# A change to a kernel

A Trainium2 kernel in Tile for eight cores. Each change is traced through the code before it is run; then its result is given, and at the end why.

## The reference

~~~python
import jax, jax.numpy as jnp
from jax import lax
import numpy as np
D_MODEL = 1024
BATCH = 1
SEQ = 1024
DEPTH = 1
D_RNN = D_MODEL
RG_HEADS = 4
RG_BLOCK = D_RNN // RG_HEADS
RG_C = 8.0
CONV4_WIDTH = 4
D_CONV = D_MODEL
CONV3_WIDTH = 3
D_FF = ((8 * D_MODEL + 3 * 256 - 1) // (3 * 256)) * 256
PLE_DIM = 256
EPS = 1e-6
IN_SPLITS = (D_RNN, D_RNN, D_CONV, D_CONV, D_CONV, D_MODEL, D_MODEL)
W_IN = sum(IN_SPLITS)
IN_OFFSETS = tuple(int(v) for v in np.cumsum(IN_SPLITS)[:-1])
kernel_name = "hybrid_rglru_shortconv_block"
def rmsnorm(x, g):
    xf = x.astype(jnp.float32)
    y = xf * lax.rsqrt(jnp.mean(xf * xf, axis=-1, keepdims=True) + EPS)
    return (y * g.astype(jnp.float32)).astype(x.dtype)
def causal_depthwise_conv(x, w):
    k_w = w.shape[0]
    t = x.shape[1]
    xp = jnp.pad(x, ((0, 0), (k_w - 1, 0), (0, 0)))
    y = xp[:, 0:t] * w[0]
    for k in range(1, k_w):
        y = y + xp[:, k:k + t] * w[k]
    return y
def block_diag_linear(x, w, b):
    bsz, t, _ = x.shape
    xh = x.reshape(bsz, t, RG_HEADS, RG_BLOCK)
    y = jnp.einsum("bthi,hij->bthj", xh, w) + b
    return y.reshape(bsz, t, RG_HEADS * RG_BLOCK)
def rg_lru(x, w_r, b_r, w_i, b_i, lam):
    r = jax.nn.sigmoid(block_diag_linear(x, w_r, b_r).astype(jnp.float32))
    i = jax.nn.sigmoid(block_diag_linear(x, w_i, b_i).astype(jnp.float32))
    log_a = -RG_C * r * jax.nn.softplus(-lam.astype(jnp.float32))
    a = jnp.exp(log_a)
    mult = jnp.sqrt(-jnp.expm1(2.0 * log_a))
    u = mult * (i * x.astype(jnp.float32))
    def step(h, au):
        a_t, u_t = au
        h = a_t * h + u_t
        return h, h
    h0 = jnp.zeros((x.shape[0], x.shape[2]), jnp.float32)
    _, hs = lax.scan(step, h0, (jnp.swapaxes(a, 0, 1), jnp.swapaxes(u, 0, 1)))
    return jnp.swapaxes(hs, 0, 1).astype(x.dtype)
def hybrid_layer(x, p_i, g_mix, w_in, conv4_w, conv4_b, w_rg_r, b_rg_r, w_rg_i, b_rg_i,
                 lru_lambda, conv3_w, w_out, g_ffn, w_gate_up, w_down, g_ple, w_ple_gate, w_ple):
    h = rmsnorm(x, g_mix)
    z = h @ w_in
    rnn_x, rnn_y, conv_b, conv_c, conv_x, gate_rnn, gate_conv = jnp.split(z, IN_OFFSETS, axis=-1)
    rnn_x = causal_depthwise_conv(rnn_x, conv4_w) + conv4_b
    y_rnn = jax.nn.gelu(rnn_y) * rg_lru(rnn_x, w_rg_r, b_rg_r, w_rg_i, b_rg_i, lru_lambda)
    y_conv = conv_b * causal_depthwise_conv(conv_c * conv_x, conv3_w)
    merged = jax.nn.sigmoid(gate_rnn) * y_rnn + jax.nn.sigmoid(gate_conv) * y_conv
    x = x + merged @ w_out
    h = rmsnorm(x, g_ffn)
    g, u = jnp.split(h @ w_gate_up, 2, axis=-1)
    x = x + (jax.nn.silu(g) * u) @ w_down
    gate = jax.nn.sigmoid(rmsnorm(x, g_ple) @ w_ple_gate)
    x = x + gate * (p_i @ w_ple)
    return x
def setup_float32(seed: int = 0) -> dict:
    key = jax.random.key(0)
    ks = jax.random.split(key, 20)
    def nrm(k, shape, fan_in):
        return jax.random.normal(k, shape, jnp.float32) * (fan_in ** -0.5)
    def gain(k, shape):
        return 1.0 + 0.05 * jax.random.normal(k, shape, jnp.float32)
    def bias(k, shape):
        return 0.02 * jax.random.normal(k, shape, jnp.float32)
    x = jax.random.normal(ks[0], (BATCH, SEQ, D_MODEL), jnp.float32)
    p = jax.random.normal(ks[1], (DEPTH, BATCH, SEQ, PLE_DIM), jnp.float32)
    g_mix = gain(ks[2], (DEPTH, D_MODEL))
    w_in = nrm(ks[3], (DEPTH, D_MODEL, W_IN), D_MODEL)
    conv4_w = nrm(ks[4], (DEPTH, CONV4_WIDTH, D_RNN), CONV4_WIDTH)
    conv4_b = bias(ks[5], (DEPTH, D_RNN))
    w_rg_r = nrm(ks[6], (DEPTH, RG_HEADS, RG_BLOCK, RG_BLOCK), RG_BLOCK)
    b_rg_r = bias(ks[7], (DEPTH, RG_HEADS, RG_BLOCK))
    w_rg_i = nrm(ks[8], (DEPTH, RG_HEADS, RG_BLOCK, RG_BLOCK), RG_BLOCK)
    b_rg_i = bias(ks[9], (DEPTH, RG_HEADS, RG_BLOCK))
    a_c = jax.random.uniform(ks[10], (DEPTH, D_RNN), jnp.float32, minval=0.9, maxval=0.999)
    a0 = a_c ** (1.0 / RG_C)
    lru_lambda = jnp.log(a0) - jnp.log1p(-a0)
    conv3_w = nrm(ks[11], (DEPTH, CONV3_WIDTH, D_CONV), CONV3_WIDTH)
    w_out = nrm(ks[12], (DEPTH, D_MODEL, D_MODEL), D_MODEL)
    g_ffn = gain(ks[13], (DEPTH, D_MODEL))
    w_gate_up = nrm(ks[14], (DEPTH, D_MODEL, 2 * D_FF), D_MODEL)
    w_down = nrm(ks[15], (DEPTH, D_FF, D_MODEL), D_FF)
    g_ple = gain(ks[16], (DEPTH, D_MODEL))
    w_ple_gate = nrm(ks[17], (DEPTH, D_MODEL, D_MODEL), D_MODEL)
    w_ple = nrm(ks[18], (DEPTH, PLE_DIM, D_MODEL), PLE_DIM)
    g_final = gain(ks[19], (D_MODEL,))
    return {"x": x, "p": p, "g_mix": g_mix, "w_in": w_in, "conv4_w": conv4_w,
            "conv4_b": conv4_b, "w_rg_r": w_rg_r, "b_rg_r": b_rg_r, "w_rg_i": w_rg_i,
            "b_rg_i": b_rg_i, "lru_lambda": lru_lambda, "conv3_w": conv3_w, "w_out": w_out,
            "g_ffn": g_ffn, "w_gate_up": w_gate_up, "w_down": w_down, "g_ple": g_ple,
            "w_ple_gate": w_ple_gate, "w_ple": w_ple, "g_final": g_final}
def reference_float32(x, p, g_mix, w_in, conv4_w, conv4_b, w_rg_r, b_rg_r, w_rg_i, b_rg_i,
              lru_lambda, conv3_w, w_out, g_ffn, w_gate_up, w_down, g_ple, w_ple_gate,
              w_ple, g_final):
    for i in range(DEPTH):
        x = hybrid_layer(x, p[i], g_mix[i], w_in[i], conv4_w[i], conv4_b[i], w_rg_r[i],
                         b_rg_r[i], w_rg_i[i], b_rg_i[i], lru_lambda[i], conv3_w[i], w_out[i],
                         g_ffn[i], w_gate_up[i], w_down[i], g_ple[i], w_ple_gate[i], w_ple[i])
    return rmsnorm(x, g_final)
_drawn_inputs = setup_float32
def setup_float32(seed=0):
    import zlib
    import numpy as np
    out = dict(_drawn_inputs(seed))
    spreads = {}
    factors = {'b_rg_r': 62.554, 'b_rg_i': 38.711, 'g_ple': 7.587}
    for name, (base, spread) in spreads.items():
        noise = np.random.default_rng([zlib.crc32(name.encode()), seed]).standard_normal(out[name].shape)
        drawn = base * np.exp(spread * noise) if base else spread * noise
        out[name] = __import__('jax').numpy.asarray(drawn.astype(out[name].dtype))
    for name, factor in factors.items():
        out[name] = (out[name] * factor).astype(out[name].dtype)
    return out
def setup_inputs():
    return {k: jnp.asarray(v).astype(jnp.bfloat16) for k, v in setup_float32(0).items()}
def reference(**inputs):
    out = reference_float32(**{k: v.astype(jnp.float32) for k, v in inputs.items()})
    return jax.tree.map(lambda v: v.astype(jnp.bfloat16), out)
~~~

## The kernel

This version passes the check below. Lines that stand in the diff are not repeated here, as marked.

~~~python
from contextlib import ExitStack
from concourse import mybir, bass
from concourse.masks import make_identity
from concourse.libnrt import PhysicalAddress, get_dma_mask_from_physical, logical_to_physical_core_id
from concourse.replica_groups import get_hbm_peer
BF = mybir.dt.bfloat16
F32 = mybir.dt.float32
ALU = mybir.AluOpType
ACT = mybir.ActivationFunctionType
ET = mybir.EngineType
EPS = 1e-6
GROUPS = [list(range(8))]
HALF = 512
TOK = 64
FFH = 1408
CHUNKS = ((0, 512), (512, 512), (1024, 384))
def input_shard_spec():
    own = ("core_a", "core_b", "hbm")
    return {
        "w_rg_r": (None, None, None, "hbm"),
        "w_rg_i": (None, None, None, "hbm"),
        "b_rg_r": (None, ("core_a", "core_b"), "hbm"),
        "b_rg_i": (None, ("core_a", "core_b"), "hbm"),
        "lru_lambda": (None, own),
        "conv3_w": (None, None, own),
        "conv4_w": (None, None, own),
        "conv4_b": (None, own),
    }
def kernel(tc, ins, outs):
    nc = tc.nc
    pe, act, dve, pool, sp = nc.tensor, nc.scalar, nc.vector, nc.gpsimd, nc.sync
    pid = sp.partition_id()
    oth = (pid // 2) * 2 + (pid + 1) % 2
    with ExitStack() as es:
        cpool = es.enter_context(tc.sbuf_pool(name="const", bufs=1))
        wpool = es.enter_context(tc.sbuf_pool(name="wts", bufs=1))
        spool = es.enter_context(tc.sbuf_pool(name="stream", bufs=2))
        psum = es.enter_context(tc.psum_pool(name="psum", bufs=1))
        es.enter_context(tc.manual_schedule(engines={ET.PE, ET.Activation, ET.SP, ET.DVE, ET.Pool}))
        def mm_tile(name):
# ... lines 41 to 46 stand in the diff
        dve.memset(rowsA[:], 0.0)
        rowsC = cpool.tile([16, 128], BF, name="rowsC")
        dve.memset(rowsC[:], 0.0)
        expo = cpool.tile([128, 2], F32, name="expo")
        dve.memset(expo[:], -0.5)
        mone = cpool.tile([128, 1], F32, name="mone")
# ... lines 53 to 60 stand in the diff
        p1 = ppool.enter_context(tc.sbuf_pool(name="p1", bufs=1))
        queue = []
        def ld(out, in_, limit=896 * 1024):
            q = sp.dma_start(out=out, in_=in_)
            ahead = 0
            for other, size in reversed(queue):
                if ahead + size > limit:
                    tc.add_manual_dep(
                        q.ins, other.ins.name,
                        mybir.DependencyInfo(mybir.DependencyClass.Sync, mybir.DependencyReason.DATA),
                        reason="bound the loads in flight")
                    break
                ahead += size
            size = 2
            for n in out.shape:
                size *= n
            queue.append((q, size))
        x_ap = ins["x"][0]
        xraw = {}
        def load_x(tt):
            xraw[tt] = p1.tile([128, 1024], BF, name=f"xraw{tt}", tag="xraw", bufs=4)
            ld(xraw[tt][:], x_ap[tt * 128:(tt + 1) * 128, :])
        load_x(0)
        act.dma_start(out=rowsA[0:8, :], in_=ins["g_mix"][0].rearrange("(k p) -> k p", p=128))
        act.dma_start(out=rowsA[8:9, :], in_=ins["lru_lambda"][:, :])
        for tt in range(1, 4):
            load_x(tt)
        pool.dma_start(out=rowsA[9:13, :], in_=ins["conv4_w"][0])
        pool.dma_start(out=rowsA[13:14, :], in_=ins["conv4_b"][:, :])
        pool.dma_start(out=rowsA[14:17, :], in_=ins["conv3_w"][0])
        pool.dma_start(out=rowsA[17:18, :], in_=ins["b_rg_r"][0])
        pool.dma_start(out=rowsA[18:19, :], in_=ins["b_rg_i"][0])
        win = {}
        w_in = ins["w_in"][0].rearrange("(k p) c -> p k c", p=128)
# ... lines 95 to 107 stand in the diff
        for gi, nm in enumerate(("w_rg_r", "w_rg_i")):
            flat = ins[nm][0].rearrange("h i j -> (h i) j")
            ld(wrg[:, gi, 0, :], flat[bass.ds(pid * 128, 128), :])
# ... lines 111 to 123 stand in the diff
        pr = cpool.tile([128, 256], BF, name="pr")
        for s in range(2):
            ld(pr[s * 64:(s + 1) * 64, :], ins["p"][0, 0][bass.ds(pid * TOK + s * HALF, TOK), :])
        wgu_v = ins["w_gate_up"][0].rearrange("(k p) c -> p k c", p=128)
        for off, ln in CHUNKS:
            for base in (0, FFH, 2 * FFH, 3 * FFH):
                for kh in range(4):
                    sl = slice(kh * 2, kh * 2 + 2)
                    ld(wgu[:, sl, base + off:base + off + ln], wgu_v[:, sl, base + off:base + off + ln])
        gfin = cpool.tile([128, 512], BF, name="gfin")
        for c in range(2):
            ld(gfin[c * 64:(c + 1) * 64, :], ins["g_final"][c * 512:(c + 1) * 512].partition_broadcast(64))
        xbuf = p1.tile([128, 3 + 1024], BF, name="xbuf")
        vbuf = p1.tile([128, 2 + 1024], BF, name="vbuf")
        for t, n in ((xbuf, 3), (vbuf, 2)):
            dve.memset(t[:, 0:n], 0.0)
        hzero = cpool.tile([128, 1], F32, name="hzero")
        dve.memset(hzero[:], 0.0)
        hprev = [hzero[:]]
        def ft(name):
            return p1.tile([128, 512], F32, name=name, tag="f", bufs=5)
        def bt(name):
            return p1.tile([128, 512], BF, name=name, tag="b", bufs=7)
        colsA = cpool.tile([128, 32], F32, name="colsA")
        colsC = cpool.tile([128, 16], F32, name="colsC")
        def columns(rows, cols, n):
            t = tp_tile("tpr", [128, n])
            pe.transpose(t[:], rows[:], ident[0:n, 0:n])
            dve.tensor_copy(cols[:], t[:])
        gmix = lambda k: colsA[:, k:k + 1]
        lam = colsA[:, 8:9]
        w4 = [colsA[:, 9 + i:10 + i] for i in range(4)]
# ... lines 156 to 161 stand in the diff
        l2 = cpool.tile([128, 4], F32, name="l2")
        cc = cpool.tile([128, 2], F32, name="cc")
        def decay():
            act.activation(lt[:, 1:2], lam, ACT.Abs)
            act.activation(lt[:, 2:3], lt[:, 1:2], ACT.Exp, scale=-1.0)
            pool.tensor_scalar(lt[:, 3:4], lt[:, 2:3], 1.0, None, op0=ALU.add)
            act.activation(lt[:, 4:5], lt[:, 3:4], ACT.Ln)
            pool.tensor_scalar(lt[:, 5:6], lt[:, 3:4], -1.0, 1e-30, op0=ALU.add, op1=ALU.max)
            pool.tensor_tensor(lt[:, 6:7], lt[:, 5:6], mone[:], op=ALU.pow)
            pool.tensor_tensor(l2[:, 0:1], lt[:, 4:5], lt[:, 6:7], op=ALU.mult)
            pool.tensor_scalar(l2[:, 1:2], lt[:, 3:4], 1.0, None, op0=ALU.is_equal)
            pool.tensor_tensor(l2[:, 0:1], l2[:, 0:1], l2[:, 1:2], op=ALU.add)
            pool.tensor_tensor(l2[:, 2:3], l2[:, 0:1], lt[:, 2:3], op=ALU.mult)
            pool.tensor_scalar(l2[:, 3:4], lam, -1.0, 0.0, op0=ALU.mult, op1=ALU.max)
# ... lines 176 to 227 stand in the diff
            b = xbuf
            a0 = ft("cva")
            dve.tensor_scalar(a0[:], b[:, lo:lo + 512], w4[0], b4, op0=ALU.mult, op1=ALU.add)
            for j in range(1, 4):
                a1 = ft("cvb") if j < 3 else p1.tile([128, 512], BF, name="xc", tag="xc", bufs=2)
                dve.scalar_tensor_tensor(a1[:], b[:, lo + j:lo + j + 512], w4[j], a0[:], op0=ALU.mult, op1=ALU.add)
                a0 = a1
            return a0
        def entered(buffers, stream, sems=1):
            c = tc.collective(replica_groups=GROUPS, shared_outs=buffers, sems=sems, stream=stream)
            co = c.__enter__()
            return c, co, co.sems
        mTs = {}
        scrap = cpool.tile([128, 1], F32, name="scrap")
        def preload(func):
# ... lines 243 to 251 stand in the diff
            for arm in tc.SwitchCoreId([ET.Pool], n=128):
                peer = get_hbm_peer(arm.pa)
# ... lines 254 to 264 stand in the diff
            s0 = p1.tile([128, 512], F32, name="s0", tag="s0", bufs=1)
            pool.tensor_scalar(s0[:], vbuf[:, lo:lo + 512], w3[0], None, op0=ALU.mult)
            s1 = p1.tile([128, 512], F32, name="s1", tag="s1", bufs=1)
            pool.tensor_scalar(s1[:], vbuf[:, lo + 1:lo + 513], w3[1], None, op0=ALU.mult)
            s2 = p1.tile([128, 512], F32, name="s2", tag="s2", bufs=1)
            pool.tensor_scalar(s2[:], vbuf[:, lo + 2:lo + 514], w3[2], None, op0=ALU.mult)
            pool.tensor_tensor(s2[:], s2[:], s1[:], op=ALU.add)
            pool.tensor_tensor(s2[:], s2[:], s0[:], op=ALU.add)
            hook("X3")
            mT = spool.tile([128, 8, TOK], BF, name="mT")
            cx, co, (rem,) = entered([mT[:]], f"a{h}")
            psY = block(h, "Y")
            G = bt("G")
# ... lines 278 to 285 stand in the diff
                pe.matmul(pr_[:], wrg[:, gi, 0, :], xcw[:], start=True, stop=False)
# ... lines 287 to 292 stand in the diff
            act.activation(a[:], tr[:], ACT.Exp, bias=cc[:, 0:1], scale=cc[:, 0:1])
            th = ft("th")
            act.activation(th[:], tr[:], ACT.Tanh, bias=cc[:, 1:2], scale=cc[:, 1:2])
            ti = bt("ti")
            act.activation(ti[:], pg[1][:], ACT.Tanh, bias=hb[:, 1:2], scale=0.5)
            hook("rg")
            a2 = ft("a2")
            dve.tensor_tensor(a2[:], a[:], a[:], op=ALU.mult)
            m2 = ft("m2")
            dve.scalar_tensor_tensor(m2[:], a2[:], 1.0, th[:], op0=ALU.add, op1=ALU.mult)
            mu = ft("mu")
            act.activation(mu[:], m2[:], ACT.Sqrt, scale=0.25)
            preload(ACT.Gelu_apprx_tanh)
            wi = ft("wi")
            dve.scalar_tensor_tensor(wi[:], ti[:], 1.0, xcw[:], op0=ALU.add, op1=ALU.mult)
            yc = bt("yc")
            dve.tensor_tensor(yc[:], s2[:], psB[:], op=ALU.mult)
            u = ft("u")
            dve.tensor_tensor(u[:], wi[:], mu[:], op=ALU.mult)
            hs = p1.tile([128, 512], F32, name="hs", tag="hs", bufs=1)
            dve.tensor_tensor_scan(hs[:], a[:], u[:], hprev[0], op0=ALU.mult, op1=ALU.add)
            if h == 0:
                hprev[0] = cpool.tile([128, 1], F32, name="hlast")[:]
                dve.tensor_copy(hprev[0], hs[:, 511:512])
            psR = block(h, "GR")
            tR = bt("tR")
            act.activation(tR[:], psR[:], ACT.Tanh, scale=0.5)
            hook("GR")
            psG = block(h, "GC")
            tG = bt("tG")
            act.activation(tG[:], psG[:], ACT.Tanh, scale=0.5)
            if h == 1:
                preload(ACT.Silu)
            gh = bt("gh")
            dve.tensor_tensor(gh[:], G[:], hs[:], op=ALU.mult)
            e1 = bt("e1")
            dve.scalar_tensor_tensor(e1[:], tR[:], 1.0, gh[:], op0=ALU.add, op1=ALU.mult)
            e2 = bt("e2")
            dve.scalar_tensor_tensor(e2[:], tG[:], 1.0, yc[:], op0=ALU.add, op1=ALU.mult)
            m = p1.tile([128, 512], BF, name="m", tag="m", bufs=2)
            dve.tensor_tensor(m[:], e1[:], e2[:], op=ALU.add)
            n = co.remote_dma_broadcast_einops(mT[:], m[:], remote_sem=rem,
                                               rearrange="R p (S t) -> S p R t", sizes=dict(S=8))
            co.wait_inc(rem, n, acquire=[mT[:]])
            cx.__exit__(None, None, None)
            mTs[h] = mT
        x1 = [spool.tile([128, 512], F32, name=f"x1_{s}", bufs=1) for s in range(2)]
# ... lines 340 to 371 stand in the diff
                pe.matmul(ps[0:64, :ln], lhsT, ra, start=(i == 0), stop=(i == n - 1))
                pe.matmul(ps[64:128, :ln], lhsT, rb, start=(i == 0), stop=(i == n - 1))
        sums = {}
        def w_out_stage(s):
            ps = mm_tile("pso")
# ... lines 377 to 383 stand in the diff
            hT = hTs[s]
            base = 2 * FFH * up + off
            ps = mm_tile("gu")
            colmm(ps, [(hT[:, k % 4, k // 4, :], wgu[:, k, base:base + ln],
                        wgu[:, k, base + FFH:base + FFH + ln]) for k in range(8)], ln)
            pss[s, ci, up] = ps
        def gu_act(s, ci):
            ln = CHUNKS[ci][1]
            sl = sls[ci % 2]
            act.activation(sl[:, :ln], pss[s, ci, 0][:, :ln], ACT.Silu, scale=r_[s])
            dve.scalar_tensor_tensor(avs[s, ci][:, :ln], pss[s, ci, 1][:, :ln], r_[s], sl[:, :ln],
                                     op0=ALU.mult, op1=ALU.mult)
        def gu_chunk(s, ci):
            gu_mm(s, ci, 0)
            gu_mm(s, ci, 1)
            gu_act(s, ci)
        def act_T(s, ci):
            av = avs[s, ci]
            off, ln = CHUNKS[ci]
            nb = ln // 128
            tp = tp_tile("tpa", [128, 4, 2, TOK])
            for j in range(nb):
                pe.transpose(tp[:, j, :, :], av[:, j * 128:(j + 1) * 128], ident[:])
            j0 = off // 128
            dve.tensor_copy(aTs[s][:, j0:j0 + nb, :, :], tp[:, 0:nb, :, :])
        psd = {}
        def down(s, lo, hi, f0=0, fn=512):
            if lo == 0:
                psd[s] = aux_tile("psd")
            for kk in range(lo, hi):
                for c in range(2):
                    pe.matmul(psd[s][c * 64:(c + 1) * 64, 0:fn], aTs[s][:, kk % 11, kk // 11, :],
                              wd[:, kk, c * 512 + f0:c * 512 + f0 + fn], start=(kk == 0), stop=(kk == 21))
            if hi == 22:
                sl = slice(f0, f0 + fn)
                dve.tensor_tensor(xb[s][:, sl], psd[s][:, 0:fn], x1[s][:, sl], op=ALU.add)
                dve.tensor_tensor(x1[s][:, sl], psd[s][:, 0:fn], x1[s][:, sl], op=ALU.add)
                sq = spool.tile([128, 512], BF, name="sqs", tag="sqs", bufs=1)
                st = late.tile([128, 1], F32, name=f"sd{s}{f0}")
                act.activation(sq[:, 0:fn], x1[s][:, sl], ACT.Square, accum_out=st[:])
                sums.setdefault((s, "d"), []).append(st[:])
        def ple_p(s):
            ps = mm_tile("psp")
            colmm(ps, [(pT[:, k, s, :], wpl[:, k, 0:512], wpl[:, k, 512:1024]) for k in range(2)])
            act.activation(pps[s][:], ps[:], ACT.Copy, scale=0.5)
        def ple_q(s, sl):
            pool.tensor_tensor(x1[s][:, sl], x1[s][:, sl], pps[s][:, sl], op=ALU.add)
        psz = {}
        PIECES = (slice(0, 256), slice(256, 512))
        def ple_mm(s, f, ks=(0, 1, 2, 3, 4, 5, 6, 7), first=True, last=True):
            if first:
                psz[s, f] = mm_tile("psz")
            ps = psz[s, f]
            for k in ks:
                for c in range(2):
                    lo = c * 512 + f * 256
                    pe.matmul(ps[c * 64:(c + 1) * 64, 0:256], hTs[s][:, k % 4, k // 4, :], wpg[:, k, lo:lo + 256],
                              start=(first and k == ks[0]), stop=(last and k == ks[-1]))
        fin = {0: [], 1: []}
        def ple_act(s, f):
            sl = PIECES[f]
            act.activation(tgs[s][:, sl], psz[s, f][:, 0:256], ACT.Tanh, scale=r_[s])
        def ple_dve(s, f):
            sl = PIECES[f]
            tg = tgs[s][:, sl]
            dve.tensor_tensor(tg, tg, pps[s][:, sl], op=ALU.mult)
            dve.tensor_tensor(x1[s][:, sl], tg, x1[s][:, sl], op=ALU.add)
            sq = spool.tile([128, 512], BF, name="sqs", tag="sqs", bufs=1)
            st = late.tile([128, 1], F32, name=f"st{s}{f}")
            act.activation(sq[:, 0:256], x1[s][:, sl], ACT.Square, accum_out=st[:])
            fin[s].append(st[:])
        def out_send(s, co, sems):
            ev = wout[:, :, s * 512:(s + 1) * 512]
            for arm in tc.SwitchCoreId([ET.Pool], n=512):
                node, rank = arm.node_id_4, arm.logical % 8
                root = PhysicalAddress.from_phys(
                    logical_to_physical_core_id(arm.logical - rank, node), node_id=node)
                co.remote_dma(ev[:, rank, :], obs[s][:], remote_sem=sems[rank // 4], pid=root.pnc,
                              routing_id=root.rid,
                              dma_engine_mask=get_dma_mask_from_physical(arm.pa.phys, root.phys))
                if rank:
                    for sem, n in ((sems[0], 4), (sems[1], 2)):
                        for i in range(n):
                            co.remote_sem_update(sem, pid=arm.pa.pnc, routing_id=arm.pa.rid, dma_engine_mask=0xFFFF)
            for g, n in ((0, 64), (1, 32)):
                co.wait_inc(sems[g], n, acquire=[ev[:, g * 4:(g + 1) * 4, :]])
        def out_store(s):
            ev = wout[:, :, s * 512:(s + 1) * 512]
            o_v = outs[0][0].rearrange("(s r t) (c f) -> s c t r f", s=2, r=8, c=2)
            for arm in tc.SwitchCoreId([ET.SP], n=512):
                if arm.logical % 8 == 0:
                    for g in range(2):
                        for c in range(2):
# ... lines 477 to 530 stand in the diff
        late = es.enter_context(tc.sbuf_pool(name="late", bufs=1, reuse_waits="tile"))
        sls = [late.tile([128, 512], BF, name=f"sl{i}") for i in range(2)]
        avs = {}
        for s in range(2):
# ... lines 535 to 546 stand in the diff
        for q in range(22):
# ... lines 548 to 572 stand in the diff
        for k in range(2):
            pe.transpose(tpp[:, k, :, :], pr[:, k * 128:(k + 1) * 128], ident[:])
        dve.tensor_copy(pT[:], tpp[:])
        ALL = slice(0, 512)
# ... lines 577 to 583 stand in the diff
        down(1, 8, 22, 0, 384)
        ple_q(1, A)
        ple_mm(0, 0)
        ple_act(0, 0)
        hidden_T(1, "g_ple", (0, 1, 2))
        ple_dve(0, 0)
        ple_mm(0, 1)
        ple_act(0, 1)
        ple_dve(0, 1)
        down(1, 0, 22, 384, 128)
# ... lines 594 to 600 stand in the diff
        ple_mm(1, 1, (3, 7), False, True)
        ple_act(1, 1)
# ... lines 603 to 611 stand in the diff
        out_store(0)
        out_store(1)
~~~

## The check

Each version is built for the chip and then run in the instruction-level simulator with its race detector on. The run must end, and the outputs must be finite and agree with the reference within bounds. A version can fail by a data race, a semaphore race, a deadlock, NaN or inf, wrong values, a read of memory that it has not written, or a refusal by the build. The simulator fills memory that was never written with NaN and refuses most reads of bytes that still belong to an earlier tile. Tile gives a tile its slot at its first write; tiles of one tag take their slots in the order in which the code first writes them, while other ready work may be reordered; a deadlock over slots is found when the kernel is built.

## Change 1, to the kernel above

~~~diff
--- before.py
+++ after.py
@@ -41,6 +41,8 @@
             return psum.tile([128, 512], F32, name=name, tag="mm", bufs=4)
         def aux_tile(name):
             return psum.tile([128, 512], F32, name=name, tag="aux", bufs=2)
+        def tp_f32(name):
+            return psum.tile([128, 512], F32, name=name, tag="tp", bufs=2)
         def tp_tile(name, shape):
             return psum.tile(shape, BF, name=name, tag="tp", bufs=2)
         rowsA = cpool.tile([32, 128], BF, name="rowsA")
@@ -53,8 +55,14 @@
         dve.memset(mone[:], -1.0)
         ident = cpool.tile([128, 128], BF, name="ident")
         make_identity(nc, ident[:])
-        pair = cpool.tile([128, 128], F32, name="pair")
-        dve.memset(pair[:], 0.0)
+        pairs = {}
+        for kf in (1, 4):
+            pairs[kf] = cpool.tile([128, 128], F32, name=f"pair{kf}")
+            dve.memset(pairs[kf][:], 0.0)
+            for a in range(2):
+                for b in range(2):
+                    dve.tensor_scalar(pairs[kf][a * 64:(a + 1) * 64, b * 64:(b + 1) * 64],
+                                      ident[a * 64:(a + 1) * 64, a * 64:(a + 1) * 64], kf / 1024, None, op0=ALU.mult)
         wout = wpool.tile([128, 8, 1024], BF, name="wout")
         wgu = wpool.tile([128, 8, 5632], BF, name="wgu")
         ppool = es.enter_context(ExitStack())
@@ -95,13 +103,18 @@
         def load_win(name, blk, idx):
             win[name] = p1.tile([128, 8, 128], BF, name="win_" + name)
             ld(win[name][:], w_in[:, :, bass.ds(idx * 128 + blk * 1024, 128)])
+        xs = []
+        def load_xs(s):
+            t = cpool.tile([128, 512], BF, name=f"xs{s}")
+            for c in range(2):
+                ld(t[c * 64:(c + 1) * 64, :],
+                   x_ap[bass.ds(pid * TOK + s * HALF, TOK), c * 512:(c + 1) * 512])
+            xs.append(t)
         load_win("Xw", 0, pid)
         load_win("C", 3, pid)
-        load_x(4)
-        load_x(5)
+        load_xs(0)
+        load_xs(1)
         load_win("X3", 4, pid)
-        load_x(6)
-        load_x(7)
         load_win("Y", 1, pid)
         load_win("B", 2, pid)
         wrg = p1.tile([128, 2, 2, 128], BF, name="wrg")
@@ -111,13 +124,6 @@
             ld(wrg[:, gi, 1, :], flat[bass.ds(oth * 128, 128), :])
         load_win("GR", 5, pid)
         load_win("GC", 6, pid)
-        xs = []
-        for s in range(2):
-            t = cpool.tile([128, 512], BF, name=f"xs{s}")
-            for c in range(2):
-                ld(t[c * 64:(c + 1) * 64, :],
-                   x_ap[bass.ds(pid * TOK + s * HALF, TOK), c * 512:(c + 1) * 512])
-            xs.append(t)
         w_out_v = ins["w_out"][0].rearrange("(k p) c -> p k c", p=128)
         for q in range(8):
             ld(wout[:, q, :], w_out_v[:, q, :])
@@ -156,6 +162,7 @@
         b4 = colsA[:, 13:14]
         w3 = [colsA[:, 14 + i:15 + i] for i in range(3)]
         hb = cpool.tile([128, 2], F32, name="hb")
+        gcol_mix = colsA[:, 0:8].rearrange("p (c j) -> p j c", c=2)
         gcol = {"g_ffn": colsC[:, 0:8].rearrange("p (c j) -> p j c", c=2),
                 "g_ple": colsC[:, 8:16].rearrange("p (c j) -> p j c", c=2)}
         lt = cpool.tile([128, 8], F32, name="lt")
@@ -176,52 +183,49 @@
             pool.tensor_tensor(lt[:, 7:8], l2[:, 2:3], l2[:, 3:4], op=ALU.add)
             pool.tensor_scalar(cc[:, 0:1], lt[:, 7:8], -4.0, None, op0=ALU.mult)
             pool.tensor_scalar(cc[:, 1:2], lt[:, 7:8], 4.0, None, op0=ALU.mult)
-        xT, xns, rss = {}, {}, {}
-        def front_sq(h, g, all_act):
-            if g == 0:
-                xT[h] = p1.tile([128, 8, 512], BF, name=f"xT{h}")
-                xns[h] = []
-            ms = p1.tile([128, 2], F32, name="ms", tag="ms", bufs=4)
-            me = p1.tile([128, 2], F32, name="me", tag="me", bufs=4)
-            rss[h, g] = p1.tile([128, 2], F32, name="rs", tag="rs", bufs=4)
+        xT = [p1.tile([128, 8, 512], BF, name="xT0"), p1.tile([128, 8, 8, TOK], BF, name="xT1")]
+        xns, rss = [], {}
+        def front_sq(g, all_act):
+            ms = p1.tile([128, 2], F32, name="ms", tag="ms", bufs=2)
+            me = p1.tile([128, 2], F32, name="me", tag="me", bufs=2)
+            rss[g] = p1.tile([128, 2], F32, name="rs", tag="rs", bufs=2)
             for i in range(2):
-                xr = xraw[h * 4 + g * 2 + i]
+                xr = xraw[g * 2 + i]
                 sq = p1.tile([128, 1024], BF, name="xn", tag="xn", bufs=4)
-                xns[h].append(sq)
+                xns.append(sq)
                 if i == 0 or all_act:
                     act.activation(sq[:], xr[:], ACT.Square, scale=1.0 / 32, accum_out=ms[:, i:i + 1])
                 else:
                     dve.scalar_tensor_tensor(sq[:], xr[:], 1.0 / 1024, xr[:], op0=ALU.mult, op1=ALU.mult,
                                              accum_out=ms[:, i:i + 1])
             pool.tensor_scalar(me[:], ms[:], EPS, None, op0=ALU.add)
-            pool.tensor_tensor(rss[h, g][:], me[:], expo[:, 0:2], op=ALU.pow)
-        def front_scale(h, g):
+            pool.tensor_tensor(rss[g][:], me[:], expo[:, 0:2], op=ALU.pow)
+        def front_scale(g):
             for i in range(2):
-                dve.tensor_scalar(xns[h][g * 2 + i][:], xraw[h * 4 + g * 2 + i][:], rss[h, g][:, i:i + 1], None,
-                                  op0=ALU.mult)
+                dve.tensor_scalar(xns[g * 2 + i][:], xraw[g * 2 + i][:], rss[g][:, i:i + 1], None, op0=ALU.mult)
         tps = {}
-        def front_Tmm(h, kp, toks, tag="tp"):
-            if toks[0] == 0:
-                tps[h, kp] = psum.tile([128, 2, 512], BF, name="tp", tag=tag, bufs=2 if tag == "tp" else 4)
-            tp = tps[h, kp]
+        def front_T(g, kp, tag):
+            tps[g, kp] = psum.tile([128, 2, 256], BF, name="tp", tag=tag, bufs=2 if tag == "tp" else 4)
             for kk in range(2):
                 k = kp * 2 + kk
-                for i in toks:
-                    pe.transpose(tp[:, kk, i * 128:(i + 1) * 128], xns[h][i][:, k * 128:(k + 1) * 128], ident[:])
-        def front_ev(h, kp, on_act):
+                for i in range(2):
+                    pe.transpose(tps[g, kp][:, kk, i * 128:(i + 1) * 128],
+                                 xns[g * 2 + i][:, k * 128:(k + 1) * 128], ident[:])
+        def front_ev(g, kp, on_act):
             for kk in range(2):
                 k = kp * 2 + kk
+                out = xT[0][:, k, g * 256:(g + 1) * 256]
                 if kk in on_act:
-                    act.activation(xT[h][:, k, :], tps[h, kp][:, kk, :], ACT.Copy, scale=gmix(k))
+                    act.activation(out, tps[g, kp][:, kk, :], ACT.Copy, scale=gmix(k))
                 else:
-                    dve.tensor_scalar(xT[h][:, k, :], tps[h, kp][:, kk, :], gmix(k), None, op0=ALU.mult)
-        def front_T(h, kp):
-            front_Tmm(h, kp, (0, 1, 2, 3))
-            front_ev(h, kp, (0,))
+                    dve.tensor_scalar(out, tps[g, kp][:, kk, :], gmix(k), None, op0=ALU.mult)
+        def block_mm(ps, h, name, lo=0, n=512):
+            for k in range(8):
+                rhs = xT[0][:, k, lo:lo + n] if h == 0 else xT[1][:, :, k, :]
+                pe.matmul(ps[:, lo:lo + n], win[name][:, k, :], rhs, start=(k == 0), stop=(k == 7))
         def block(h, name):
             ps = mm_tile("ps" + name)
-            for k in range(8):
-                pe.matmul(ps[:], win[name][:, k, :], xT[h][:, k, :], start=(k == 0), stop=(k == 7))
+            block_mm(ps, h, name)
             return ps
         def conv4(h):
             lo = h * 512
@@ -243,9 +247,12 @@
             act.activation(scrap[:], hzero[:], func)
         def half(h, hook):
             lo = h * 512
-            xco = p1.tile([128, 512], BF, name="xco", tag="xco", bufs=2)
-            cx, co, (rem,) = entered([xco[:]], f"x{h}")
-            ps = block(h, "Xw")
+            if h == 0:
+                cx, co, rem, xco, ps = first
+            else:
+                xco = p1.tile([128, 512], BF, name="xco", tag="xco", bufs=2)
+                cx, co, (rem,) = entered([xco[:]], f"x{h}")
+                ps = block(h, "Xw")
             act.copy(xbuf[:, 3 + lo:3 + lo + 512], ps[:])
             xcw = conv4(h)
             hook("Xw0")
@@ -254,11 +261,15 @@
                 co.remote_dma(xco[:], xcw[:], remote_sem=rem, pid=peer.peer_pid, routing_id=peer.peer_routing_id,
                               dma_engine_mask=peer.peer_dma_mask)
             co.wait_inc(rem, 16, acquire=[xco[:]])
-            cx.__exit__(None, None, None)
+            if h == 1:
+                cx.__exit__(None, None, None)
             hook("Xw")
             psC = block(h, "C")
             cC = bt("cC")
             act.copy(cC[:], psC[:])
+            if h == 0:
+                share_send(first_xn[0])
+                cx.__exit__(None, None, None)
             hook("C")
             psX = block(h, "X3")
             dve.tensor_tensor(vbuf[:, 2 + lo:2 + lo + 512], cC[:], psX[:], op=ALU.mult)
@@ -278,8 +289,8 @@
             act.activation(G[:], psY[:], ACT.Gelu_apprx_tanh)
             hook("Y")
             preload(ACT.Exp)
-            psB = block(h, "B")
-            hook("B")
+            if h == 0:
+                psB = block(h, "B")
             pg = []
             for gi in range(2):
                 pr_ = aux_tile("rg")
@@ -287,6 +298,8 @@
                 pg.append(pr_)
             for gi in range(2):
                 pe.matmul(pg[gi][:], wrg[:, gi, 1, :], xco[:], start=False, stop=True)
+            if h == 1:
+                psB = block(h, "B")
             tr = ft("tr")
             act.activation(tr[:], pg[0][:], ACT.Tanh, bias=hb[:, 0:1], scale=0.5)
             a = p1.tile([128, 512], F32, name="a", tag="a", bufs=1)
@@ -340,32 +353,34 @@
         xb = [spool.tile([128, 512], BF, name=f"xb_{s}", bufs=1) for s in range(2)]
         r_ = {}
         hTs, aTs = {}, {}
-        def stats_a(s):
+        def stats_a(src, name):
             sq = spool.tile([128, 512], BF, name="sqs", tag="sqs", bufs=1)
-            ss = spool.tile([128, 1], F32, name="ss", tag="ss", bufs=2)
-            act.activation(sq[:], x1[s][:], ACT.Square, accum_out=ss[:])
+            ss = cpool.tile([128, 1], F32, name=name)
+            act.activation(sq[:], src[:], ACT.Square, accum_out=ss[:])
             return ss
-        def stats_b(parts, name):
+        def stats_b(parts, name, psum_tile=None):
             n = len(parts)
             me = cpool.tile([128, n], F32, name=name + "m")
             r = cpool.tile([128, n], F32, name=name)
             for i, (ss, k) in enumerate(parts):
-                pm = aux_tile("pm")
+                pm = (psum_tile or aux_tile)("pm")
                 for j, t in enumerate(ss):
-                    pe.matmul(pm[:, 0:1], pair[:], t, start=(j == 0), stop=(j == len(ss) - 1))
-                dve.tensor_scalar(me[:, i:i + 1], pm[:, 0:1], k / 1024, k * EPS, op0=ALU.mult, op1=ALU.add)
+                    pe.matmul(pm[:, 0:1], pairs[k][:], t, start=(j == 0), stop=(j == len(ss) - 1))
+                dve.tensor_scalar(me[:, i:i + 1], pm[:, 0:1], k * EPS, None, op0=ALU.add)
             pool.tensor_tensor(r[:], me[:], expo[:, 0:n], op=ALU.pow)
             return [r[:, i:i + 1] for i in range(n)]
-        def hidden_T(s, g, js=(0, 1, 2, 3)):
+        def transposed(out, src, gains, js):
             n = len(js)
             tp = tp_tile("tph", [128, n, 2, TOK])
             for i, j in enumerate(js):
-                pe.transpose(tp[:, i, :, :], xb[s][:, j * 128:(j + 1) * 128], ident[:])
+                pe.transpose(tp[:, i, :, :], src[:, j * 128:(j + 1) * 128], ident[:])
+            sl = slice(js[0], js[0] + n)
+            dve.tensor_tensor(out[:, sl, :, :], tp[:],
+                              gains[:, sl, :].unsqueeze(3).to_broadcast([128, n, 2, TOK]), op=ALU.mult)
+        def hidden_T(s, g, js=(0, 1, 2, 3)):
             if js[0] == 0:
                 hTs[s] = spool.tile([128, 4, 2, TOK], BF, name="hT", tag="hT", bufs=2)
-            sl = slice(js[0], js[0] + n)
-            dve.tensor_tensor(hTs[s][:, sl, :, :], tp[:],
-                              gcol[g][:, sl, :].unsqueeze(3).to_broadcast([128, n, 2, TOK]), op=ALU.mult)
+            transposed(hTs[s][:], xb[s], gcol[g], js)
         def colmm(ps, k_pairs, ln=512):
             n = len(k_pairs)
             for i, (lhsT, ra, rb) in enumerate(k_pairs):
@@ -377,7 +392,7 @@
             colmm(ps, [(mTs[s][:, k, :], wout[:, k, 0:512], wout[:, k, 512:1024]) for k in range(8)])
             dve.scalar_tensor_tensor(xb[s][:], ps[:], 0.5, xs[s][:], op0=ALU.mult, op1=ALU.add)
             dve.scalar_tensor_tensor(x1[s][:], ps[:], 0.5, xs[s][:], op0=ALU.mult, op1=ALU.add)
-            sums[s] = stats_a(s)
+            sums[s] = stats_a(x1[s], f"ss{s}")
         pss = {}
         def gu_mm(s, ci, up):
             off, ln = CHUNKS[ci]
@@ -477,54 +492,59 @@
                             sp.dma_start(out=o_v[s, c][:, g * 4:(g + 1) * 4, :],
                                          in_=ev[c * 64:(c + 1) * 64, g * 4:(g + 1) * 4, :])
         warm = tp_tile("warm", [128, 128])
-        for i in range(56):
+        for i in range(50):
             pe.transpose(warm[:], ident[:], ident[:])
-        front_sq(0, 0, False)
-        front_sq(0, 1, True)
-        front_scale(0, 0)
-        front_scale(0, 1)
+        xco0 = p1.tile([128, 512], BF, name="xco", tag="xco", bufs=2)
+        cx0, co0, sems0 = entered([xco0[:], xT[1][:]], "x0", sems=2)
+        front_sq(0, False)
+        front_sq(1, True)
+        front_scale(0)
+        front_scale(1)
         for kp in range(4):
-            front_Tmm(0, kp, (0, 1), "tp" if kp < 2 else "mm")
-        colt = aux_tile("colt")[:].bitcast(BF)[:, 0:32]
-        pe.transpose(colt, rowsA[:], ident[0:32, 0:32])
-        dve.tensor_copy(colsA[:], colt)
+            front_T(0, kp, "tp" if kp < 2 else "mm")
+            if kp == 1:
+                colt = aux_tile("colt")[:].bitcast(BF)[:, 0:32]
+                pe.transpose(colt, rowsA[:], ident[0:32, 0:32])
+                dve.tensor_copy(colsA[:], colt)
+                front_ev(0, 0, (0,))
+        for kp in range(1, 4):
+            front_ev(0, kp, (0,))
+        psXw = mm_tile("psXw")
+        block_mm(psXw, 0, "Xw", 0, 256)
         for kp in range(4):
-            front_Tmm(0, kp, (2, 3))
-            front_ev(0, kp, (0,) if kp < 3 else ())
+            front_T(1, kp, "tp" if kp < 2 else "mm")
+            front_ev(1, kp, (0,) if kp < 3 else ())
+        block_mm(psXw, 0, "Xw", 256, 256)
         decay()
         pool.dma_start(out=rowsC[0:8, :], in_=ins["g_ffn"][0].rearrange("(k p) -> k p", p=128))
         pool.dma_start(out=rowsC[8:16, :], in_=ins["g_ple"][0].rearrange("(k p) -> k p", p=128))
+        first = (cx0, co0, sems0[0], xco0, psXw)
+        xh = p1.tile([128, 8, TOK], BF, name="xh")
+        def share_norm():
+            ss = stats_a(xs[1], "ssx")
+            (r,) = stats_b([([ss[:]], 1)], "rx", tp_f32)
+            xn1 = p1.tile([128, 512], BF, name="xn1")
+            dve.tensor_scalar(xn1[:], xs[1][:], r, None, op0=ALU.mult)
+            return xn1
+        def share_send(xn1):
+            transposed(xh[:].rearrange("p (c j) t -> p j c t", c=2), xn1, gcol_mix, (0, 1, 2, 3))
+            n = co0.remote_dma_broadcast_einops(
+                xT[1][:].rearrange("p r k t -> p r (k t)"), xh[:].rearrange("p k t -> p (k t)"),
+                remote_sem=sems0[1], repeat="R p f -> S p R f")
+            co0.wait_inc(sems0[1], n, acquire=[xT[1][:]])
         def hook0(at):
             if at == "Xw0":
-                front_sq(1, 0, True)
-            elif at == "Xw":
+                first_xn.append(share_norm())
                 dve.tensor_scalar(hb[:], colsA[:, 17:19], 0.5, None, op0=ALU.mult)
-                for a in range(2):
-                    for b in range(2):
-                        dve.tensor_copy(pair[a * 64:(a + 1) * 64, b * 64:(b + 1) * 64],
-                                        ident[a * 64:(a + 1) * 64, a * 64:(a + 1) * 64])
-            elif at == "C":
-                front_sq(1, 1, True)
-                front_scale(1, 0)
-            elif at == "X3":
-                front_scale(1, 1)
-            elif at == "B":
-                for kp in (0, 1):
-                    front_Tmm(1, kp, (0, 1, 2, 3))
-                    front_ev(1, kp, ())
-            elif at == "rg":
-                for kp in (2, 3):
-                    front_Tmm(1, kp, (0, 1, 2, 3))
-                    front_ev(1, kp, ())
+        first_xn = []
         def hook1(at):
             if at == "C":
                 columns(rowsC, colsC, 16)
             elif at == "Y":
                 w_out_stage(0)
-            elif at == "B":
+            elif at == "rg":
                 hidden_T(0, "g_ffn")
-            elif at == "rg":
-                (r_[0],) = stats_b([([sums[0][:]], 1.0)], "r0")
+                (r_[0],) = stats_b([([sums[0][:]], 1)], "r0", tp_f32)
         half(0, hook0)
         half(1, hook1)
         ppool.close()
@@ -535,12 +555,12 @@
             for ci in range(3 - s):
                 avs[s, ci] = late.tile([128, CHUNKS[ci][1]], BF, name=f"av{s}{ci}")
             aTs[s] = late.tile([128, 11, 2, TOK], BF, name=f"aT{s}")
-        avs[1, 2] = avs[0, 2]
+        avs[1, 2] = avs[0, 0]
         wd = late.tile([128, 22, 1024], BF, name="wd")
         wpg = late.tile([128, 8, 1024], BF, name="wpg")
         wpl = late.tile([128, 2, 1024], BF, name="wpl")
         pT = late.tile([128, 2, 2, TOK], BF, name="pT")
-        tgs = [late.tile([128, 512], F32, name=f"tg{s}") for s in range(2)]
+        tgs = [late.tile([128, 512], F32, name="tg")] * 2
         pps = [late.tile([128, 512], F32, name=f"pp{s}") for s in range(2)]
         obs = [late.tile([128, 512], BF, name=f"ob{s}") for s in range(2)]
         wd_v = ins["w_down"][0].rearrange("(k p) c -> p k c", p=128)
@@ -548,25 +568,25 @@
             ld(wd[:, q, :], wd_v[:, q, :])
         ld(wpl[:], ins["w_ple"][0].rearrange("(k p) c -> p k c", p=128))
         wpg_v = ins["w_ple_gate"][0].rearrange("(k p) c -> p k c", p=128)
-        for q in range(8):
+        for q in (0, 1, 2, 4, 5, 6, 3, 7):
             ld(wpg[:, q, :], wpg_v[:, q, :])
         gu_chunk(0, 0)
-        gu_chunk(0, 1)
+        gu_mm(0, 1, 0)
         w_out_stage(1)
+        gu_mm(0, 1, 1)
+        gu_act(0, 1)
+        hidden_T(1, "g_ffn")
         act_T(0, 0)
-        gu_mm(0, 2, 0)
-        hidden_T(1, "g_ffn")
-        gu_mm(0, 2, 1)
-        gu_act(0, 2)
-        (r_[1],) = stats_b([([sums[1][:]], 1.0)], "r1")
+        (r_[1],) = stats_b([([sums[1][:]], 1)], "r1")
         cx, co, sems = entered([wout[:]], "o", sems=4)
+        gu_chunk(1, 0)
         act_T(0, 1)
-        gu_chunk(1, 0)
-        act_T(0, 2)
         gu_chunk(1, 1)
         act_T(1, 0)
+        gu_chunk(0, 2)
+        act_T(1, 1)
         gu_chunk(1, 2)
-        act_T(1, 1)
+        act_T(0, 2)
         down(0, 0, 22)
         act_T(1, 2)
         tpp = tp_tile("tpp", [128, 2, 2, TOK])
@@ -577,7 +597,7 @@
         A, B = slice(0, 384), slice(384, 512)
         down(1, 0, 8, 0, 384)
         hidden_T(0, "g_ple")
-        (r_[0],) = stats_b([(sums[0, "d"], 4.0)], "h0")
+        (r_[0],) = stats_b([(sums[0, "d"], 4)], "h0")
         ple_p(0)
         ple_p(1)
         ple_q(0, ALL)
@@ -594,7 +614,7 @@
         ple_mm(1, 0, (0, 1, 2, 4, 5, 6), True, False)
         ple_mm(1, 1, (0, 1, 2, 4, 5, 6), True, False)
         hidden_T(1, "g_ple", (3,))
-        rf0, r_[1] = stats_b([(fin[0], 1.0), (sums[1, "d"], 4.0)], "h1")
+        rf0, r_[1] = stats_b([(fin[0], 1), (sums[1, "d"], 4)], "h1")
         ple_q(1, B)
         ple_mm(1, 0, (3, 7), False, True)
         ple_act(1, 0)
@@ -603,9 +623,10 @@
         dve.scalar_tensor_tensor(obs[0][:], x1[0][:], rf0, gfin[:], op0=ALU.mult, op1=ALU.mult)
         out_send(0, co, sems[0:2])
         ple_dve(1, 0)
+        pool.tensor_tensor(x1[1][:, 0:256], x1[1][:, 0:256], gfin[:, 0:256], op=ALU.mult)
         ple_dve(1, 1)
-        dve.tensor_tensor(x1[1][:], x1[1][:], gfin[:], op=ALU.mult)
-        (rf1,) = stats_b([(fin[1], 1.0)], "rf1")
+        pool.tensor_tensor(x1[1][:, 256:512], x1[1][:, 256:512], gfin[:, 256:512], op=ALU.mult)
+        (rf1,) = stats_b([(fin[1], 1)], "rf1")
         dve.tensor_scalar(obs[1][:], x1[1][:], rf1, None, op0=ALU.mult)
         out_send(1, co, sems[2:4])
         cx.__exit__(None, None, None)
~~~

### Trace

1. Hunks in order.
- `tp_f32`: F32 PSUM tile in tag `tp`.
- `pair` becomes `pairs[1]`, `pairs[4]`, scaled by `kf / 1024`.
- `load_xs` moves up; `load_x(4..7)` goes.
- `gcol_mix` is a view of `colsA`.
- The front end serves only half 0; `xT[1]` is `[128, 8, 8, TOK]`.
- `block_mm` takes column ranges.
- `half` takes `first` for h=0, exits x0 later and moves `psB` behind the gates for h=1.
- `stats_a`, `stats_b`, `transposed` are refactored.
- The prologue enters x0 with two semaphores; `share_norm` and `share_send` broadcast half 1's normalised shards.
- Tail: `avs[1, 2]`, one `tg` tile, a new gate/up order, Pool products with `gfin`.

2. `pairs`. Both tiles are zeroed, then the blocks (a,b) are written from `ident[a*64.., a*64..]`, input and output both starting at partition a*64. `make_identity` stands earlier. With kf=4 the matmul gives 4·sum/1024, and `dve.tensor_scalar(me..., k * EPS, None, op0=ALU.add)` adds 4·EPS, as the old formula did. Callers now pass integers 1 and 4, which are the keys. Values agree.

3. Space. Const at 32-byte padding: rowsA/rowsC 512, expo and mone 64, ident 256, pairs 1024, pr 512, gfin 1024, xs 2048, colsA/colsC 192, hzero, hb, lt, l2, cc, scrap and hlast 224, three sums 96, twelve statistics 384: 6336. Weights: 16384 + 90112 = 106496. Stream: mT 2048, x1 4096, xb 2048, sqs 1024, hT 2048 = 11264. p1: xbuf and vbuf 4160, f 10240, b 7168, xT 16384, xn 8192, xraw 8192, win 14336, wrg 1024, s0 to s2 6144, xc, xco and m 6144, a and hs 4096, ms/me/rs 192, xh and xn1 2048 = 88320. Sum 212416, against 208 KiB = 212992 (the Trainium skill's SBUF page gives about 208 KiB usable).
The late phase: 2048 + 4864 + 5632 + 45056 + 16384 + 4096 + 512 + 2048 + 4096 + 2048 + 224 = 87008, so 211104. The old late phase, by the same count, had const 5664, stream 11328 and late 89056: 212544 in all, and it built. The new peak is 128 bytes lower, so it fits.

4. PSUM tags: mm 4 + aux 2 + tp 2 = 8 banks. `tps[0,0]` and `tps[0,1]` take tp after `warm`; `tps[0,2]`, `tps[0,3]` take mm; `psXw` is the third mm, `tps[1,2]` the fourth, `tps[1,3]` the fifth. The fifth needs `tps[0,2]`'s slot, freed by `front_ev(0, 2, ...)`, which stands before the second round. `tps[1,0]` follows `front_ev(0, 0)`. Could `front_ev(0, 0)` read `colsA` unwritten? `dve.tensor_copy(colsA[:], colt)` is the line before it. No cycle.

5. `block_mm(psXw, 0, "Xw", 0, 256)` then `256, 256` in one bank. The second group's start clears the written-bits of the whole bank. Does that lose columns 0:256? Their k=0..7 chain has already stopped; the PSUM page says bits and not data are cleared, and no later matmul adds there. `act.copy` reads the tile after both groups.

6. Front end indices. `xns` has 4 entries, g*2+i = 0..3, with xn bufs=4 and xraw bufs=4; ms/me/rs have two tiles for two groups. `xT[0][:, k, g*256:(g+1)*256]` covers 512 columns in two trips. Nothing is left unwritten.

7. `share_norm`. `xs[1]` row c*64+t holds token 512 + pid*64 + t, columns c*512 onwards. Its two loads fill both partition halves. Square-sum per row, then `pairs[1]` adds rows t and 64+t and divides by 1024: the mean. The power gives r on all 128 rows. `tp_f32` takes a tp slot after the evacuated `tps[1,*]`. Queue order: ACT square, PE matmul, DVE add, Pool power, DVE scale; each waits only on earlier work. `first_xn` is defined before `half(0, hook0)` calls the hook.

8. `transposed`. Transposing columns j*128 gives partition = feature within the block and free (c,t). The output view `"p (c j) t -> p j c t"` puts this at k = c*4+j, and `gcol_mix` uses the same split over colsA 0:8; feature = c*512 + j*128 + p = k*128 + p, as `win` expects. DVE takes one PSUM input, `tp`, and an SBUF gain: legal.

9. Broadcast. `repeat="R p f -> S p R f"` places sender R's `(k t)` row in `xT[1][:, R]` on every S. The right side matches the form used for `mT`. The matmul reads `xT[1][:, :, k, :]`, free (8, 64) = 512 in order (r,t), token 512 + r*64 + t: sequential for the conv and scan. Steps along a partition only, N=512, one bank.

10. Could a peer write `xT[1]` before its owner is ready, or PE read early? It is in `entered([xco0[:], xT[1][:]], "x0", sems=2)`; `co0.wait_inc(sems0[1], n, acquire=[xT[1][:]])` precedes half 1. The pair exchange uses `sems0[0]` with 16 and the broadcast `sems0[1]` with n, so neither wait can be met by the other. The exit comes after both waits at h=0. Tuple order `(cx0, co0, sems0[0], xco0, psXw)` matches the unpacking.

11. Could the broadcast deadlock? All cores send after their pair wait, and the data of the pair send depends only on local work; `xh` depends on local work. No core needs `xT[1]` before sending. The loop does not close.

12. `psB` for h=1 is first written after the gates; its only reader, `yc`, comes later. hook("B") is gone; `hidden_T(0)` moved to "rg" after `columns` at "C" and after `w_out_stage(0)` at "Y". `hb` is written at "Xw0", before its first use. The r0 statistic uses tp rather than aux, so `pg` keeps its two aux slots.

13. Tail. `gu_mm(0, 1, 0)`, `pso`, `gu_mm(0, 1, 1)` make the fifth mm tile wait for `gu_act(0, 0)`, already queued. `r_[1]` precedes `gu_chunk(1, 0)`. `avs[1,2] = avs[0,0]`: `act_T(0, 0)` reads it before `gu_chunk(1, 2)` writes, 384 of 512 columns. `down(0, 0, 22)` follows act_T(0,0), (0,1), (0,2); `down(1, ...)` follows all three of s=1. `wout` is entered after both `w_out_stage` calls. hT's third use follows `gu_chunk(0, 2)` and `gu_chunk(1, 2)`.

14. The single `tg`: `ple_act(1, 0)` comes after `ple_dve(0, 1)`, a tracked WAR. The Pool product on `x1[1][:, 0:256]` follows the Square that reads it; the second `ple_dve` touches columns 256:512. `st` values are taken before `gfin`. Pool operands are all SBUF. A wait of `out_send(0)` needs only the first sends or, off the root, the core's own `remote_sem_update` signals, which depend on nothing in these products.

15. Weighing: no fault is found. The riskiest new access is PE's read of `xT[1]`, written by eight cores, closed by the `acquire=[xT[1][:]]` wait on its own semaphore. What remains is builder behaviour not printed: the `repeat` form and one collective carrying two exchanges. The forecast is a pass.

Verdict before the run: it passes the check (chance of passing: 83 in 100).

### Result

The version passed the check.

## Why change 1 passed

A near version gave wrong values:

~~~text
AssertionError: relative error 2.391258e-01 > 2e-2
assert 0.23912583464643145 < 0.02
~~~

From that version to this one:

~~~diff
--- before.py
+++ after.py
@@ -556,5 +556,5 @@
                 avs[s, ci] = late.tile([128, CHUNKS[ci][1]], BF, name=f"av{s}{ci}")
             aTs[s] = late.tile([128, 11, 2, TOK], BF, name=f"aT{s}")
-        avs[1, 2] = avs[0, 2]
+        avs[1, 2] = avs[0, 0]
         wd = late.tile([128, 22, 1024], BF, name="wd")
         wpg = late.tile([128, 8, 1024], BF, name="wpg")
~~~

It holds because the tile reused for the last gate/up piece has already been read. `avs[1, 2] = avs[0, 0]` makes `gu_chunk(1, 2)` write 384 columns of a 512-column tile, whose only reader for s=0, `act_T(0, 0)`, stands well before it. `act_T(1, 2)` then reads the new values.

The new order is `gu_chunk(0, 2)`, `act_T(1, 1)`, `gu_chunk(1, 2)`, `act_T(0, 2)`. With the near version's `avs[1, 2] = avs[0, 2]`, `gu_act(1, 2)` overwrites all 384 columns before `act_T(0, 2)` transposes them. `aTs[0]` blocks 8 to 10 then hold token group 1's activations, `down(0, 0, 22)` multiplies them by `wd`, and the output is finite but wrong: `relative error 2.391258e-01 > 2e-2`. The two versions differ in that line alone.

The deciding rule comes from the code: both names are one tile, and Tile orders its accesses as the program writes them, so a value overwritten before its read raises no race. In the earlier passing kernel the same alias was safe, because `act_T(0, 2)` stood before `gu_chunk(1, 2)`.

On a chip. No chip run of this version is shown, and a pass in the simulator leaves that open.

The trace in hindsight. The forecast was right. Step 13 decided it: "`act_T(0, 0)` reads it before `gu_chunk(1, 2)` writes" is the condition for the new alias, and its counterpart for `avs[0, 2]`, `act_T(0, 2)` before `gu_chunk(1, 2)`, is what the near version breaks, though the trace ranked `xT[1]` as the riskier access. Step 11 is false in "All cores send after their pair wait": `co.wait_inc(rem, 16, acquire=[xco[:]])` declares a count and holds later accesses of `xco`, and `share_send` reads `xh`, so the broadcast need not follow it. Its conclusion of no deadlock stands. Step 14 names the wrong piece in "`ple_act(1, 0)` comes after `ple_dve(0, 1)`, a tracked WAR": `ple_act(1, 0)` writes columns 0:256 of the one `tg` tile, which `ple_dve(0, 0)` reads, while `ple_dve(0, 1)` reads columns 256:512 and pairs with `ple_act(1, 1)`; both pairs stand in the right order. Step 3's sums recount to 212416, 211104 and 212544. The result settles in the simulator the doubt of step 15 about the `repeat` form. Step 15 is wrong that one collective carrying two exchanges is not printed: in the earlier passing kernel the collective `"o"` already serves both `out_send` calls.

To carry over. When a change reorders producers and transposes around tiles that share storage by a Python alias, check that each aliased tile's last reader of the old value stands in program order before the next writer, since dependency tracking keeps that order even when it is wrong.
